# A change to a kernel

A Trainium2 kernel in Tile. Each change is traced through the code before it is run; then its result is given, and at the end why.

## The inputs

From the reference program:

~~~python
D_MODEL = 1024
BATCH = 1
SEQ = 1024
DEPTH = 2
GRID_W = 64
CTX_LEN = 256
HEAD_DIM = 64
A_HEADS = 8
A_KV_HEADS = 2
B_HEADS = 8
NB_KH_MAX = 8
NB_KW = 16
C_HEADS = 16
C_KV_HEADS = 2
C_WINDOW = 128
Q_BLOCK = 128
D_FF = 2816
CONV_W = 3
ROPE_THETA = 10000.0
LN_EPS = 1e-5
RMS_EPS = 1e-6
NEG = -1e30
DN_ALPHA = (2 * DEPTH) ** 0.25
DN_BETA = (8 * DEPTH) ** -0.25
N_EVEN = (DEPTH + 1) // 2
N_ODD = DEPTH // 2
A_Q = A_HEADS * HEAD_DIM
A_KV = A_KV_HEADS * HEAD_DIM
B_W = B_HEADS * HEAD_DIM
EVEN_IN = A_Q + 2 * A_KV + 3 * B_W
EVEN_MIX = A_Q + B_W
C_Q = C_HEADS * HEAD_DIM
C_KV = C_KV_HEADS * HEAD_DIM
ODD_IN = C_Q + 2 * C_KV
ODD_MIX = C_Q
kernel_name = 'hybrid_dit_gqa_natten_swa_convffn'
_drawn_inputs = setup_inputs
def setup_inputs(seed: int = 0) -> dict:
    key = jax.random.key(seed)
    ks = jax.random.split(key, 24)
    nrm = jax.random.normal
    f32 = jnp.float32
    return {
        'x': nrm(ks[0], (BATCH, SEQ, D_MODEL), f32),
        'c': nrm(ks[1], (BATCH, D_MODEL), f32),
        'ctx': nrm(ks[2], (BATCH, CTX_LEN, D_MODEL), f32),
        'c_ctx': nrm(ks[3], (D_MODEL,), f32),
        'ada_w': nrm(ks[4], (DEPTH, D_MODEL, 6 * D_MODEL), f32) * (0.5 * D_MODEL ** -0.5),
        'ada_b': nrm(ks[5], (DEPTH, 6 * D_MODEL), f32) * 0.02,
        'ln_g': 1.0 + 0.02 * nrm(ks[6], (DEPTH, 2, D_MODEL), f32),
        'ln_b': 0.02 * nrm(ks[7], (DEPTH, 2, D_MODEL), f32),
        'ev_w_in': nrm(ks[8], (N_EVEN, D_MODEL, EVEN_IN), f32) * D_MODEL ** -0.5,
        'ev_w_out': nrm(ks[9], (N_EVEN, EVEN_MIX, D_MODEL), f32) * (EVEN_MIX ** -0.5 * DN_BETA),
        'ev_q_gain': 1.0 + 0.02 * nrm(ks[10], (N_EVEN, HEAD_DIM), f32),
        'ev_k_gain': 1.0 + 0.02 * nrm(ks[11], (N_EVEN, HEAD_DIM), f32),
        'ev_rpb': 0.5 * nrm(ks[12], (N_EVEN, B_HEADS, 2 * NB_KH_MAX - 1, 2 * NB_KW - 1), f32),
        'od_w_in': nrm(ks[13], (N_ODD, D_MODEL, ODD_IN), f32) * D_MODEL ** -0.5,
        'od_w_out': nrm(ks[14], (N_ODD, ODD_MIX, D_MODEL), f32) * (ODD_MIX ** -0.5 * DN_BETA),
        'od_sink': nrm(ks[15], (N_ODD, C_HEADS), f32),
        'ffn_w_up': nrm(ks[16], (DEPTH, D_MODEL, 2 * D_FF), f32) * D_MODEL ** -0.5,
        'ffn_conv_w': nrm(ks[17], (DEPTH, CONV_W, 2 * D_FF), f32) * CONV_W ** -0.5,
        'ffn_conv_b': 0.02 * nrm(ks[18], (DEPTH, 2 * D_FF), f32),
        'ffn_w_down': nrm(ks[19], (DEPTH, D_FF, D_MODEL), f32) * (D_FF ** -0.5 * DN_BETA),
    }
def setup_inputs(seed=0):
    import zlib
    import numpy as np
    out = dict(_drawn_inputs(seed))
    spreads = {}
    factors = {'ctx': 5.948,
     'ada_b': 6.028,
     'ev_q_gain': 8.0,
     'ev_k_gain': 8.0,
     'ev_rpb': 42.631,
     'od_sink': 42.365,
     'ffn_conv_b': 8.0}
    for name, (base, spread) in spreads.items():
        noise = np.random.default_rng([zlib.crc32(name.encode()), seed]).standard_normal(out[name].shape)
        drawn = base * np.exp(spread * noise) if base else spread * noise
        out[name] = __import__('jax').numpy.asarray(drawn.astype(out[name].dtype))
    for name, factor in factors.items():
        out[name] = (out[name] * factor).astype(out[name].dtype)
    return out
~~~

## The kernel

This version passes the check below. Parts that the changes do not touch are left out, as marked.

~~~python
import math
from contextlib import ExitStack
import concourse.bass as bass
import concourse.tile as tile
from concourse import mybir
from concourse.masks import make_identity
from concourse._compat import with_exitstack
F = mybir.dt.float32
R = mybir.dt.float32r
AF = mybir.ActivationFunctionType
ALU = mybir.AluOpType
AX = mybir.AxisListType
PSUM = bass.MemoryType.PSUM
D = 1024
KT = 8
NLAT = 8
# ... lines 17 to 28 left out
def f32(ap):
    return ap.bitcast(F)
class Kern:
    def __init__(self, ctx, tc, io, upto=99, dbg=None):
        self.ctx, self.tc, self.nc, self.io = ctx, tc, tc.nc, io
        self.upto, self.dbg = upto, dbg or {}
        self.n = 0
# ... lines 36 to 38 left out
    def pool(self, name, bufs=1, side=None, space=None):
# ... lines 40 to 42 left out
        return self.tc.tile_pool(
            name=self.nm(name), bufs=bufs, side=side, reuse_waits="tile", **kw
        )
    def t(self, pool, shape, tag, dt=F, bufs=None):
        kw = {} if bufs is None else {"bufs": bufs}
        return pool.tile(shape, dt, tag=tag, name=self.nm(tag), **kw)
# ... lines 49 to 59 left out
        self.ident = self.t(cst, [128, 128], "ident")
# ... lines 61 to 74 left out
        for nm, sh in (
            ("qA", [4, 128, 2, TALL]), ("kA", [1, 128, 2, TALL]), ("vA", [TALL, 2, HD]),
            ("qB", [4, 128, 2, TALL]), ("kB", [4, 128, 2, TALL]), ("vB", [TALL, 8, HD]),
            ("yT0", [D, TALL]), ("x1", [TLAT, D]), ("x1c", [TCTX, D]),
            ("xnc", [TCTX, D]), ("x2", [TLAT, D]), ("ada", [2, 2, 6, D]), ("adp", [6, 128, D]),
            ("qC0", [4, 128, 2, TLAT]), ("qC1", [4, 128, 2, TLAT]), ("kC", [1, 128, 2, TALL]), ("vC", [TALL, 2, HD]),
# ... lines 81 to 110 left out
    def cols_late(self, tp, ppool, rows, tag, pool=None, bufs=1):
# ... lines 112 to 125 left out
    def cols(self, tp, ppool, rows, tag, pool=None, bufs=1):
# ... lines 127 to 181 left out
    def ada_items(self, tp, bank, jobs, W=256, nraw=1, nacc=2):
# ... lines 183 to 254 left out
        ps = bank()
# ... lines 256 to 278 left out
        ps = bank()
# ... lines 280 to 286 left out
    def mod_cols(self, tp, pp, lg, lb, mods, tag):
        nc = self.nc
        rows = [self.row128(lg), self.row128(lb)]
# ... lines 290 to 303 left out
    def stats(self, st, s6):
        nc = self.nc
        mv = self.t(st, [128, 2], "mv", bufs=3)
        nc.vector.bn_aggr(mv, s6.rearrange("p a b -> p (a b)"))
        rs = self.t(st, [128, 1], "rs", bufs=3)
        nc.gpsimd.tensor_scalar(rs, mv[:, 1:2], LN_EPS, 1.0, ALU.add, ALU.mult)
        nc.gpsimd.tensor_tensor(rs, rs, self.mhalf[:, :1], ALU.pow)
        return mv, rs
    def ln(self, st, z, s6, both):
        nc = self.nc
        mv, rs = self.stats(st, s6)
        n = 512 if both else D
        if both:
            nm = self.t(st, [128, 1], "nm")
# ... lines 318 to 322 left out
    def build_hT(self, st, pp, xn, ab, hi, lo, bufs=2, tags=("tr", "tr"), eng=None,
                 qs=(0, 1)):
        nc = self.nc
        for q in qs:
            ps = self.t(pp, [128, 512], tags[q]).rearrange("p (j t) -> p j t", j=4)
            for j in range(4):
                k = 4 * q + j
                nc.tensor.transpose(
                    ps[:, j, :], xn[:, k * 128 : (k + 1) * 128], self.ident
                )
            sg = self.t(st, [128, 4, 128], "hst", bufs=bufs)
            for j in range(4):
                k = 4 * q + j
                nc.scalar.activation(
                    sg[:, j, :], ps[:, j, :], AF.Identity,
                    bias=ab[:, 1, k : k + 1], scale=ab[:, 0, k : k + 1],
                )
            h, l, s = hi[:, 4 * q : 4 * q + 4], lo[:, 4 * q : 4 * q + 4], sg
            nc.vector.tensor_copy(h, s)
            (eng or nc.gpsimd).tensor_sub(l, s, f32(h))
    def mm3(self, ps, lh, ll, rh, rl, first, last):
        nc = self.nc
        nc.tensor.matmul(ps, lh, rh, start=first, stop=False)
        nc.tensor.matmul(ps, lh, rl, start=False, stop=False)
        nc.tensor.matmul(ps, ll, rh, start=False, stop=last)
    def prod_tok(self, pp, hT, t, ws, n):
        hi, lo, o = hT(t)
        ps = self.t(pp, [128, 512], "mm")
# ... lines 351 to 388 left out
    def hi_lo(self, st, ps, m, n, tag, scale=None):
# ... lines 390 to 399 left out
    def put_T(self, st, pp, src, nh, dst, t, scale=None):
        nc = self.nc
        m = nh // 2
        ps = self.t(pp, [128, 4, 128], "tr")
# ... lines 404 to 413 left out
    def l0_project(self):
# ... lines 415 to 417 left out
        H = [
# ... lines 419 to 423 left out
        xs = io["x"].rearrange("(r s c) d -> s r c d", r=16, s=8, c=8)
# ... lines 425 to 443 left out
        st = e1.enter_context(self.pool("st"))
# ... lines 445 to 452 left out
        def group(i, k):
# ... lines 454 to 459 left out
            nc.scalar.activation(
                sg[:, :n], ps[:, :n], AF.Identity,
                bias=m0[:, 0, k, v : v + 1], scale=m0[:, 1, k, v : v + 1],
            )
            hi = H[i][0][:, k].rearrange("p (j t) -> p j t", t=128)
            lo = H[i][1][:, k].rearrange("p (j t) -> p j t", t=128)
# ... lines 466 to 476 left out
        for nm, g in (("q", gq), ("k", gk)):
# ... lines 478 to 537 left out
        late = []
# ... lines 539 to 666 left out
    def smax1(self, sp, P, n, negm, nsink=None):
# ... lines 668 to 677 left out
    def pipeline(self, slices):
        fifo, late, pend = [], [], []
# ... lines 680 to 684 left out
        def take(pop, chunk, keep):
            flush(keep)
            n = 0
            while fifo and pop > 0:
# ... lines 689 to 691 left out
                w, first, last, bank = fifo.pop(0)
# ... lines 693 to 726 left out
    def pv4_banks(self, tp, pt, O, P, cols, vv, vts, dst, sp, queue):
        nc = self.nc
        m = len(cols)
        def bank(i):
# ... lines 731 to 739 left out
            def late():
                for a in range(2):
                    nc.tensor.matmul(
                        O[a * HD : (a + 1) * HD], vv[:, vts[i], :],
                        pT[:, a * 256 : (a + 1) * 256], start=(i == 0), stop=(i == m - 1),
                        skip_group_check=True,
                    )
                if i == m - 1:
                    y = self.t(sp, [128, 2, 128], "y", bufs=3)
                    nc.scalar.copy(y.rearrange("p a b -> p (a b)"), O)
                    queue.dma_start(dst, y)
            return late
        return [(1, i == 0, i == m - 1, lambda i=i: bank(i)) for i in range(m)]
    def pv2_banks(self, tp, pt, box, o, po, P, cols, v_of, vts, first, last, done):
        nc = self.nc
        m = len(cols)
        def bank(i):
# ... lines 757 to 767 left out
            def late():
                if i == 0 and first:
                    box["O"] = self.t(po, [128, 512], "pv")
                O = box["O"][:, o : o + 128]
                for x in range(n):
                    for a in range(2):
                        s = 2 * x + a
                        nc.tensor.matmul(
                            O[a * HD : (a + 1) * HD], v_of(a, vts[i + x]),
                            pT[:, s * 128 : (s + 1) * 128],
                            start=(i + x == 0), stop=(i + x == m - 1),
                            skip_group_check=True,
                        )
                if i + 2 >= m and last:
                    done()
# ... lines 783 to 789 left out
    def attn_ab(self):
        with ExitStack() as es:
            Pp = es.enter_context(self.pool("aP", bufs=8, side="right"))
            tp = es.enter_context(self.pool("aT", bufs=9, side="right"))
            sp = es.enter_context(self.pool("asm", bufs=2, side="right"))
# ... lines 795 to 800 left out
            sb, first, bias = self.slices_b(pools, es, eb)
# ... lines 802 to 808 left out
    def groups_a(self, pools):
        nc, d = self.nc, self.d
        Pp, tp, sp, ps, pt, po = pools
        kp, qp = self.ak, self.aq
        if True:
            kvs, qb = {}, {}
            def group(kv, t, first):
# ... lines 816 to 828 left out
                def ctx_part():
                    kk = kvs[kv][0]
                    qs = qb[kv, t - t % 2]
# ... lines 832 to 852 left out
                def lat_part(j):
                    kk = kvs[kv][0]
                    qs = qb[kv, t - t % 2]
# ... lines 856 to 898 left out
    def slices_b(self, pools, es, eb):
        nc, d, io = self.nc, self.d, self.io
        Pp, tp, sp, ps, pt, po = pools
# ... lines 902 to 935 left out
        def bias(j, a):
# ... lines 937 to 946 left out
        def unit(j, gs, box):
            kk, qs = hd[j]["k"], hd[j]["q"]
# ... lines 949 to 969 left out
            lo, hi = max(g - 1, 0), min(g + 2, NLAT)
# ... lines 971 to 988 left out
        def banks(j, gs, box):
# ... lines 990 to 1007 left out
            lo, hi = max(g - 1, 0), min(g + 2, NLAT)
# ... lines 1009 to 1083 left out
    def out_project(self, w_out, yT, order, xsrc, gate_of, finish, st, wx, pp,
# ... lines 1085 to 1100 left out
        for t in order:
# ... lines 1102 to 1120 left out
            s6 = self.t(st, [128, 2, 6], "s6", bufs=3)
# ... lines 1122 to 1146 left out
    def open_h2(self, name, n, side="right", off=0, pad=0):
# ... lines 1148 to 1150 left out
    def l0_out(self, h2l, h2c, pu):
        nc, io, d = self.nc, self.io, self.d
        with ExitStack() as es:
# ... lines 1154 to 1167 left out
            xs = io["x"].rearrange("(r s c) d -> s r c d", r=16, s=8, c=8)
# ... lines 1169 to 1173 left out
            def finish(t, xn):
                if t < NLAT:
                    self.build_B(st, pt, xn, self.m1[0], h2l, t, d["T0"], nc.gpsimd)
                    dst = xd[t]
                else:
                    o = slice((t - 8) * 128, (t - 7) * 128)
                    hi, lo = (v[:, :, o] for v in h2c)
                    self.build_hT(st, pt, xn, self.m1[1], hi, lo, bufs=3)
                    dst = d["x1c"][o, :]
                nc.gpsimd.dma_start(dst, xn)
            def first_up():
                W = self.early = {}
# ... lines 1186 to 1207 left out
    def ctx_up(self, pu, ws, h):
        T = h[0].shape[2]
        ps = self.t(pu, [128, 2, T], "u")
# ... lines 1211 to 1217 left out
    def ffn(self, pu0, h, xsrc, gate_row, norm, W, dT, finish):
        nc, io = self.nc, self.io
        T = h[0].shape[2]
        nt = T // 128
        NP = NF // 2
# ... lines 1223 to 1229 left out
        with ExitStack() as es, self.tc.manual_schedule(engines=every):
# ... lines 1231 to 1235 left out
            pd = es.enter_context(self.pool("fd", space=PSUM))
# ... lines 1237 to 1240 left out
            u, rows, raws, gts, wd, gb, make = W["u"], {}, {}, {}, {}, [], {}
            def row(f):
                rows[f] = self.t(raw, [128, D], "raw")
                nc.sync.dma_start(rows[f], dn[:, f, :])
# ... lines 1245 to 1261 left out
            for f in range(1, NP + 2):
# ... lines 1263 to 1283 left out
                new = []
# ... lines 1285 to 1333 left out
    def build_B(self, st, pp, xn, ab, B, t, dT, queue):
# ... lines 1335 to 1338 left out
        for q in range(2):
# ... lines 1340 to 1346 left out
            for j in range(4):
                k = 4 * q + j
                nc.scalar.activation(
                    s[:, j, :], ps[:, j, :], AF.Identity,
                    bias=ab[:, 1, k : k + 1], scale=ab[:, 0, k : k + 1],
# ... lines 1352 to 1368 left out
    def build_B1(self, st, pp, xn, ab, B, t, dT):
# ... lines 1370 to 1373 left out
        for q in range(2):
# ... lines 1375 to 1381 left out
            for j in range(4):
                k = 4 * q + j
                nc.scalar.activation(
                    s[:, j, :], ps[:, j, :], AF.Identity,
                    bias=ab[:, 1, k : k + 1], scale=ab[:, 0, k : k + 1],
# ... lines 1387 to 1430 left out
    def first_parts(self, l):
        def f():
            W = self.all_parts(self.up_raws(l, 0))
            self.early = (W, self.up_raws(l, 1))
# ... lines 1435 to 1443 left out
    def up_parts(self, raws):
# ... lines 1445 to 1448 left out
        def half(i, v):
# ... lines 1450 to 1481 left out
    def load_T(self, tp, stage, dT, m, off):
        nc = self.nc
        h, lo = (self.at(tp, (4, 512), f"T{m}{x}", o, o) for x, o in (("h", off), ("l", 0)))
        rs = [stage(c) for c in range(2)]
        n, J = dT.shape[2], dT.shape[4]
        part = [(0, 0, n // 2), (1, n // 2, n - 1), (1, n - 1, n)]
        def rows(c, a, b):
            if J == 128 and b == n:
                return self.tlast[m].unsqueeze(1)
            r = rs[c].rearrange("p a k j -> p (a k j)").rearrange(
                "p (t k j) -> p t k j", k=4, j=J
            )
            return r[:, a - c * n // 2 : b - c * n // 2]
# ... lines 1495 to 1503 left out
    def ffn2(self, l, B, hps, T, dT, xsrc, gate_row, view, begin, finish, norm, jobs=(),
# ... lines 1505 to 1507 left out
        NP = NF // 2
        E = mybir.EngineType
        every = {E.PE, E.Activation, E.DVE, E.Pool, E.SP}
        with ExitStack() as es:
# ... lines 1512 to 1546 left out
            def centre(u, f):
                cv = self.t(up, [128, TLAT], "cv", bufs=2)
                nc.scalar.activation(
                    cv, u, AF.Identity, bias=cc[3][:, f : f + 1], scale=cc[1][:, f : f + 1]
                )
                return cv
            def sides(cv, u, f):
                n = TLAT - 1
                for o, i, x in ((1, 0, 0), (0, 1, 2)):
                    nc.vector.scalar_tensor_tensor(
                        cv[:, o : o + n], u[:, i : i + n], cc[x][:, f : f + 1],
                        cv[:, o : o + n], ALU.mult, ALU.add,
                    )
            class conv:
                def __init__(s, ua, ug, p):
                    s.u, s.p = (ua, ug), p
# ... lines 1563 to 1575 left out
            class none:
# ... lines 1577 to 1579 left out
            if pre:
                W = early[0][0]
# ... lines 1582 to 1692 left out
        with ExitStack() as es, self.tc.manual_schedule(engines=every):
            zp = es.enter_context(self.pool("fz"))
            gp[0] = es.enter_context(self.pool("fgs", bufs=2 * last + 2 - len(share[1])))
            pd = es.enter_context(self.pool("fd", space=PSUM))
            z = [self.t(zp, [128, D], f"z{t}") for t in range(NLAT)]
            s6 = [self.t(zp, [128, 2, 6], f"s6{t}") for t in range(NLAT)]
            gate = self.t(zp, [128, D], "gate")
            def mm(i, t, ps):
                w, x = ga[i][t // 4], wd[i]
                c = slice((t % 4) * 128, (t % 4) * 128 + 128)
                self.mm3(ps, w[:, 0, c], w[:, 1, c], x[:, 0], x[:, 1],
                         i % NP == 0, i % NP == NP - 1)
            def add(n, t, tt):
                s = slice(n * 512, (n + 1) * 512)
                nc.vector.tensor_add(z[t][:, s], z[t][:, s], tt)
                nc.vector.bn_stats(s6[t][:, n], z[t][:, s])
            es2 = ExitStack()
            rp[:] = [es2.enter_context(self.pool("fr", bufs=6, side="right"))]
            with ExitStack() as e2:
                tp = e2.enter_context(self.pool("ft", side="right"))
                gb = [self.t(tp, [128, D], f"gb{x}") for x in range(2)]
                def rows(t):
                    nc.sync.dma_start(z[t], xsrc(t))
                def scale(t):
                    nc.vector.tensor_mul(z[t], z[t], gb[0])
                    nc.vector.tensor_add(z[t], z[t], gb[1])
                bank = [self.t(pd, [128, 512], f"d{t}") for t in range(NLAT)]
                side = self.ada_ahead(tp, jobs[10:], nc.gpsimd)
                tts = []
                for i in range(NP):
                    for j in range(4 if i == 0 else i + last, i + last + 1):
                        load(j)
                    if i == 1:
                        for x, row in zip(gb, norm):
                            self.bcast(x, row)
                        self.bcast(gate, gate_row)
                    if 2 <= i < 2 + NLAT:
                        rows(i - 2)
                    for t in range(NLAT):
                        mm(i, t, bank[t])
                        if i == NP - 1:
                            tts.append(self.t(tp, [128, 512], "tt", bufs=NLAT))
                            nc.vector.tensor_mul(tts[t], bank[t], gate[:, :512])
                    if i == 2:
                        for x in gb:
                            nc.vector.tensor_scalar(x, x, ALPHA, None, ALU.mult)
                    if 4 <= i < 4 + NLAT:
                        scale(i - 4)
                    if i:
                        next(side, None)
                bank = [self.t(pd, [128, 512], f"d{t}") for t in range(NLAT)]
                for i in range(NP, NP + 4):
                    load(i + last)
                    for t in range(NLAT):
                        mm(i, t, bank[t])
                    next(side, None)
                    for t in (2 * (i - NP), 2 * (i - NP) + 1):
                        add(0, t, tts[t])
                for _ in side:
                    pass
            for i in range(NP + 4, 2 * NP - last):
                load(i + last)
                for t in range(NLAT):
                    mm(i, t, bank[t])
# ... lines 1757 to 1782 stand in the diff
        HF = NF // 4
        def load(tag, i, n):
            r = self.t(tp, [128, 512], tag)
            nc.sync.dma_start(r, w[:, f + i * HF, n * 512 : (n + 1) * 512])
            return r
        def sub(o, x, y, i):
            nc.vector.tensor_sub(o, x, y)
            nc.gpsimd.dma_start(V[i * HF + f], o)
        for f in range(HF):
# ... lines 1792 to 1806 left out
    def ffn7(self, l, B, hps, T, dT, xsrc, gate_row, view, begin, finish, norm,
# ... lines 1808 to 1810 left out
        NP = NF // 2
# ... lines 1812 to 1814 left out
        with ExitStack() as es:
# ... lines 1816 to 1836 left out
            def raw():
                rp.append(rp.pop(0))
                return self.t(rp[0], [128, 2, 512], "raw")
            def load(j):
# ... lines 1841 to 1850 left out
                for i, w in enumerate(self.split([r[:, i] for i in range(m)], 512)):
                    wd[s + i] = w
                if j < 3:
                    for i, w in enumerate(self.split([g[:, i] for i in range(m)], 512)):
# ... lines 1855 to 1864 left out
            def centre(tag, u, f):
                cv = self.t(up, [128, TLAT], tag)
                nc.scalar.activation(
                    cv, u, AF.Identity, bias=cc[3][:, f : f + 1], scale=cc[1][:, f : f + 1]
                )
                return cv
            def sides(cv, u, f):
                n = TLAT - 1
                for o, i, x in ((1, 0, 0), (0, 1, 2)):
                    nc.vector.scalar_tensor_tensor(
                        cv[:, o : o + n], u[:, i : i + n], cc[x][:, f : f + 1],
                        cv[:, o : o + n], ALU.mult, ALU.add,
# ... lines 1877 to 1879 left out
            half = {}
            class conv:
                def __init__(s, ua, ug, i):
                    s.u, s.i, s.p = (ua, ug), i, ORDER[i]
# ... lines 1884 to 1893 left out
                def store(s):
                    f, x = s.i // 2, s.a
                    nc.vector.tensor_mul(x, x, s.g)
                    if s.i % 2 == 0:
                        half["k"] = x
# ... lines 1899 to 1902 left out
                    k = half["k"]
                    nc.vector.tensor_add(k[:, 512:], k[:, 512:], x[:, 512:])
                    put(0, f, k[:, 512:])
                def mix(s):
                    f, x, k = s.i // 2, s.a, half["k"]
# ... lines 1908 to 1915 left out
            class none:
# ... lines 1917 to 1919 left out
            if pre:
                W = early[0][0]
# ... lines 1922 to 2033 left out
        with ExitStack() as es, self.tc.manual_schedule(engines=every):
            zp = es.enter_context(self.pool("fz"))
            gp[0] = es.enter_context(self.pool("fgs", bufs=6))
            pd = es.enter_context(self.pool("fd", space=PSUM))
            z = [self.t(zp, [128, D], f"z{t}") for t in range(NLAT)]
            s6 = [self.t(zp, [128, 2, 6], f"s6{t}") for t in range(NLAT)]
# ... lines 2040 to 2044 left out
            gb = [self.t(gbp, [128, D], f"gb{x}") for x in range(2)]
            rp[:] = [fr]
            X, Y = ([self.t(pd, [128, 512], f"d{x}{t}") for t in range(4)] for x in "xy")
            banks = (Y, X, X, Y, Y, X, Y)
            NS = 7 * HF
            last = 9
            def mm(i, t):
                q, f = divmod(i, HF)
                c = slice(t * 128, t * 128 + 128)
                for k, (a, b) in enumerate(((0, 0), (0, 1), (1, 0))):
                    nc.tensor.matmul(
                        banks[q][t], ga[i][:, a, c], wd[i][:, b],
                        start=q < 2 and f + k == 0, stop=f == HF - 1 and k == 2,
                        skip_group_check=True,
                    )
            def evict(t, n, ps, v=None):
# ... lines 2061 to 2068 left out
                nc.vector.bn_stats(s6[t][:, n], z[t][:, s])
            def scale(t):
                nc.vector.tensor_mul(z[t], z[t], gb[0])
                nc.vector.tensor_add(z[t], z[t], gb[1])
            def end(t):
                finish(t, z[t], s6[t])[0]()
            jobs = {}
            def job(i, f, *a):
                jobs.setdefault(i, []).append(lambda: f(*a))
            def start():
                for x, row in zip(gb, norm):
                    self.bcast(x, row)
                self.bcast(gate, gate_row)
            def alpha():
                for x in gb:
                    nc.vector.tensor_scalar(x, x, ALPHA, None, ALU.mult)
# ... lines 2085 to 2088 left out
            for t in range(NLAT):
                job(8 + 3 * t, lambda t: nc.sync.dma_start(z[t], xsrc(t)), t)
                job((20 + 3 * t) if t < 4 else (46 + 2 * (t - 4)), scale, t)
            job(16, alpha)
            job(36, begin, es, pd)
# ... lines 2094 to 2103 left out
            for i in range(NS - last):
# ... lines 2105 to 2109 left out
                for t in range(4):
                    mm(i, t)
                for f in jobs.pop(i, ()):
                    f()
            assert not jobs and 2 * ahead > NS
            for t in range(4):
                for i in range(NS - last, NS):
                    mm(i, t)
                evict(4 + t, 0, Y[t])
                end(4 + t)
    def scale_rows(self, x, dr, g, b):
        nc = self.nc
        nc.vector.tensor_mul(x, x, g)
        nc.vector.tensor_add(x, x, b)
        nc.gpsimd.dma_start(dr, x)
    def l1_project(self, H, abc, wkv, kv):
        nc, io, d = self.nc, self.io, self.d
        with ExitStack() as es:
# ... lines 2128 to 2136 left out
            nc.vector.tensor_scalar(snk, snk, -1.0, None, ALU.mult)
# ... lines 2138 to 2141 left out
            def hT(t):
                if t < NLAT:
                    return H["l"][0], H["l"][1], t * 128
                return H["c"][0], H["c"][1], (t - 8) * 128
            gb, xs = {}, {}
            def load_rows(t):
                if t == 0:
                    for n in ("ln_g", "ln_b"):
                        gb[n] = self.t(st, [128, 512], n)
                        self.bcast(gb[n], io[n][0, 1, :512])
                if t < NLAT:
                    x = self.t(self.raw, [128, D], "raw")[:, :512]
                    xs[t] = x, d["x2"][t * 128 : (t + 1) * 128, :512]
                    nc.sync.dma_start(*xs[t])
            def ev_kv(t, ps):
                self.put_v(st, ps[:, 128:256], 2, d["vC"][t * 128 : (t + 1) * 128])
                k = self.t(st, [128, 512], "q", bufs=3)
                r = H["r"] if t < 2 else rp
                if t < NLAT:
                    self.rope(st, ps, 2, r[:, t, 0:HD], r[:, t, HD:], k[:, :128])
                else:
                    nc.scalar.copy(k[:, :128], ps[:, :128])
                return lambda: self.put_T(st, pt, k, 2, d["kC"], t)
            def ev_q(h0):
                def ev(t, ps):
# ... lines 2167 to 2171 left out
                    if h0:
                        load_rows(t + 1)
                        self.scale_rows(*xs.pop(t), gb["ln_g"], gb["ln_b"])
# ... lines 2175 to 2186 left out
                yield
                for _ in self.ada_sum(
                    st, lambda: self.t(pa, [128, 512], "small"), acc, 1, 0, part, o, 512
                ):
                    yield
            def products(t, ws, n, evac):
                hi, lo, o = hT(t)
                ps = self.t(pp, [128, 512], "mm")
                for k in range(KT):
                    self.mm3(
# ... lines 2197 to 2205 stand in the diff
                s6 = self.t(st, [128, 2, 6], "s6c")
                for i in range(2):
                    nc.vector.bn_stats(s6[:, i, :], xc[:, i * 512 : (i + 1) * 512])
                mv, rs = self.stats(st, s6)
                nm = self.t(st, [128, 1], "nmc")
                nc.vector.tensor_scalar(nm, mv[:, 0:1], rs, -1.0, ALU.mult, ALU.mult)
                nc.scalar.activation(xc, xc, AF.Identity, bias=nm, scale=rs)
                return xc
            def turn_c(t, xc):
                hi, lo = (v[:, :, t * 128 : (t + 1) * 128] for v in H["c"])
                self.build_hT(st, pt, xc, abc, hi, lo, bufs=2, eng=nc.vector)
            late, xc, sums = [], {}, {}
            warm = self.t(st, [128, 1], "warm")
            def sum_load(t):
                if t < NLAT:
                    sums[t] = sum_rows(t)
# ... lines 2222 to 2233 stand in the diff
                    sum_load(t + 1)
                    if t in (2, 3):
                        xc[t - 2] = rows_c(t - 2)
                    products(t, wq, 512, ev_q(0))
                    if t in (3, 4):
                        turn_c(t - 3, xc[t - 3])
                    next(sums[t])
                    for _ in sums.pop(t - 1, ()):
                        pass
                    if t == 5:
                        for c in (8, 9):
                            products(c, wkv, 256, ev_kv)
                        wq2 = self.load_in(w, 512, 512, nc.vector, range(4))
                wq2 += self.load_in(w, 512, 512, nc.vector, range(4, KT))
                self.ckv = {0: self.load_kvC(self.ck, 0)}
                load_rows(0)
                for t in range(NLAT):
                    products(t, wq2, 512, ev_q(512))
                    if t == 0:
                        for _ in sums.pop(NLAT - 1):
                            pass
                    if t == 3:
                        self.cqb = {(0, 0, 0): self.load_qC(self.cq, 0, 0, 0)}
                        a = d["ada"]
                        self.m3 = self.mod_cols(
                            st, pa, io["ln_g"][1, 0], io["ln_b"][1, 0],
# ... lines 2260 to 2263 left out
                self.q_last = late.pop()
                for f in late:
                    f()
    def load_kvC(self, kp, kv):
        d = self.d
        return (
            self.load_k(kp, d["kC"][0, kv * HD : (kv + 1) * HD]),
            self.load_v(kp, d["vC"][:, kv]),
        )
    def load_qC(self, qp, kv, t, b):
        return self.load_q(
            qp, self.d[f"qC{kv}"][2 * b : 2 * b + 2, :, :, t * 128 : t * 128 + 256]
        )
    def attn_c(self):
        nc, d, io = self.nc, self.d, self.io
        self.mix = (4, 10)
        with self.eC as es:
# ... lines 2281 to 2284 left out
            sp = es.enter_context(self.pool("csm", bufs=2, side="right"))
# ... lines 2286 to 2288 left out
            def row():
                return self.t(Pp, [128, 641], "P")[:, :512]
            def turn_last():
                ps = self.t(pt, [128, 512], "T").rearrange("p (j t) -> p j t", j=4)
                for j in range(4):
                    nc.tensor.transpose(
                        ps[:, j], self.q_last[:, j * 128 : (j + 1) * 128], self.ident
                    )
                dv = d["qC1"].rearrange("j p l t -> l p j t")
                for l, v in enumerate(self.hi_lo(self.ring, ps, 4, 128, "w", HD ** -0.5)):
                    nc.sync.dma_start(dv[l][:, :, TLAT - 128 :], v)
            xs, gb = {}, []
            def x_load(t):
                if t == 0:
# ... lines 2303 to 2310 stand in the diff
                    io["w_out1"], i // 2, i % 2, row()
# ... lines 2312 to 2321 stand in the diff
            def group(kv, t, b):
                lo, hi = max(t - 1, 0), min(t + 2, NLAT)
                o = 640 if t == 0 else 0
                n = 256 + (hi - lo) * 128
                h0 = kv * 8 + b * 4
                ts = slice(t * 128, (t + 1) * 128)
                box = {}
                def load():
                    if t == 0 and b == 0 and kv not in kvs:
                        kvs[kv] = self.load_kvC(kp, kv)
                    if t % 2 == 0 and (kv, t, b) not in qb:
                        qb[kv, t, b] = self.load_qC(qp, kv, t, b)
                def scores():
# ... lines 2335 to 2337 left out
                    def unit(j):
                        def f():
                            if j == 0:
                                negm[0] = self.t(sp, [128, 4], "nm", bufs=3)
                            kk, vv = kvs[kv]
                            qs = qb[kv, t - t % 2, b]
                            s = [self.t(ps, [128, 1024], "S") for _ in range(2)]
                            for c, k in (
                                (slice(256, 512), slice(TLAT, TALL)),
                                (slice(512, 256 + n), slice(lo * 128, hi * 128)),
                            ):
                                self.qk_pair(
                                    [x[:, c] for x in s], qs[:, j], kk, qt, k
                                )
                            for a in range(2):
                                h = 2 * j + a
                                p = self.t(Pp, [128, 641], "P")
                                nc.vector.tensor_tensor_reduce(
                                    p[:, :n], s[a][:, 256 : 256 + n], msk[:, o : o + n], -1.0,
                                    snk[:, h0 + h : h0 + h + 1], ALU.add, ALU.min,
                                    negm[0][:, h : h + 1],
                                )
                                P.append(p)
                                self.smax1(
                                    sp, p, n, negm[0][:, h : h + 1], snk[:, h0 + h : h0 + h + 1]
                                )
# ... lines 2364 to 2367 left out
                def values():
                    return self.pv4_banks(
                        tp, pt, O[:, t % 2 * 256 : t % 2 * 256 + 256], box["P"], [128 * i for i in range(n // 128)], kvs[kv][1],
                        [8, 9] + list(range(lo, hi)),
                        d["yT1"][h0 * 64 : h0 * 64 + 256, ts].rearrange(
                            "(a p) t -> p a t", p=128
                        ), sp, nc.scalar if t >= 6 else nc.sync,
                    )
                return load, scores
            with self.manual_pe():
                self.pipeline(self.slices([
                    group(kv, t + i, b) for t in range(0, NLAT, 2)
                    for kv in range(2) for b in range(2) for i in range(2)
                ], side))
    def l1_out(self, h2l, px):
        nc, io, d = self.nc, self.io, self.d
        with ExitStack() as es:
# ... lines 2385 to 2393 left out
            def rows(name):
                return lambda t: d[name][t * 128 : (t + 1) * 128, :]
            def finish(t, xn):
                self.build_B1(st, pt, xn, ab, h2l, t, d["T1"])
                nc.gpsimd.dma_start(rows("x3")(t), xn)
# ... lines 2399 to 2416 left out
            self.out_project(
                io["w_out1"], d["yT1"], list(range(8)),
                rows("x2"), lambda t: gate, finish, st, wx, pp,
                after=first_x, last=rest, mid=weights,
            )
    def run(self):
# ... lines 2423 to 2429 left out
        def rows(name):
            return lambda t: d[name][t * 128 : (t + 1) * 128, :]
# ... lines 2432 to 2439 left out
        box, H, HP = {}, {}, []
        def finish_c(st, z):
            for t in range(2):
                nc.gpsimd.dma_start(rows("xnc")(t), z[t])
        norm = (io["ln_g"][0, 0], io["ln_b"][0, 0])
        hT, T = self.ffn(pu0, h2c, rows("x1c"), a[0, 1, 5], norm, self.early, d["T0"], finish_c)
        hps = [hl, hT]
        hc.__exit__(None, None, None)
        pu.__exit__(None, None, None)
        def begin_l(es, pd):
            p, H["l"] = self.open_h2("h1l", TLAT)
            HP.append(p)
            HP.append(self.pool("rp0", side="right"))
            H["r"] = self.t(HP[-1].__enter__(), [128, 2, 128], "rp")
# ... lines 2454 to 2473 stand in the diff
            if i == 0:
                for k in (0, 4):
                    wraw.append(self.t(self.raw, [128, 4, 256], "raw"))
                    nc.sync.dma_start(wraw[-1], wv[:, k : k + 4, 1024:1280])
            for r in (wraw[0][:, :2], wraw[0][:, 2:]) if i == 0 else (wraw[1][:, 2 * i - 2 : 2 * i],):
                (w2,) = self.split([r], 512)
                v = w2.rearrange("p l (k n) -> p l k n", n=256)
                wkv.extend((v[:, 0, k], v[:, 1, k]) for k in range(2))
# ... lines 2482 to 2488 stand in the diff
                         *wkv[k], k == 0, k == KT - 1)
            nc.scalar.copy(kv[t], ps[:, :256])
        def view0(u, h):
            return u.rearrange("p (h r s c) -> p h s r c", h=2, r=8, s=8)[:, h]
        def view1(u, h):
            return u[:, h * 512 : (h + 1) * 512]
        self.ffn2(0, h2l, hps, T, d["T0"], rows("x1"), a[0, 0, 5], view0, begin_l, finish_l, norm,
                  jobs=[(1, p, 0, o) for p in (2, 3, 4, 5) for o in range(0, D, 256)], early=self.early, ahead=ahead, fill=fill)
        p, H["c"] = self.open_h2("h1c", TCTX)
        HP.append(p)
# ... lines 2499 to 2502 left out
        self.l1_project(H, self.m2[1], wkv, kv)
# ... lines 2504 to 2515 left out
        def begin_o(es, pd):
# ... lines 2517 to 2521 left out
        def finish_o(t, z, s6):
            st = box["st"]
            mv, rs = self.stats(st, s6)
            def norm_t():
                nc.vector.scalar_tensor_tensor(
                    z, z, mv[:, 0:1], box["g"], ALU.subtract, ALU.mult
                )
                nc.vector.scalar_tensor_tensor(z, z, rs, box["b"], ALU.mult, ALU.add)
                q = nc.gpsimd if t < 4 else nc.sync
                q.dma_start(io["out"][t * 128 : (t + 1) * 128, :], z)
            return norm_t, None
        self.ffn7(1, h2l, [hl, pxc], {}, d["T1"], rows("x3"), a[1, 0, 5], view1, begin_o, finish_o,
# ... lines 2534 to 2559 left out
def _constants():
# ... lines 2561 to 2575 left out
    rs = np.clip(r - 4, 0, 8)
    row = (r[None, :] >= rs[:, None]) & (r[None, :] < rs[:, None] + 8)
    mb = [row] * 3
    for s in range(3):
        dx = (8 * (s - 1) + c)[None, :] - c[:, None]
        mb.append((dx >= -8) & (dx <= 7))
# ... lines 2582 to 2604 left out
def kernel(**inputs):
# ... lines 2606 to 2620 left out
    io["out"] = nc.dram_tensor("out_0_dram", (1024, 1024), F, kind="ExternalOutput").ap()
# ... lines 2622 to 2625 left out
~~~

## The check

Each version is built for the chip and then run in the instruction-level simulator with its race detector on. The run must end, and the outputs must be finite and agree with the reference within bounds. A version can fail by a data race, a semaphore race, a deadlock, NaN or inf, wrong values, a read of memory that it has not written, or a refusal by the build. The simulator fills memory that was never written with NaN and refuses most reads of bytes that still belong to an earlier tile. Tile gives a tile its slot at its first write; tiles of one tag take their slots in the order in which the code first writes them, while other ready work may be reordered; a deadlock over slots is found when the kernel is built. The race detector takes semaphore waits and drains, with what follows from them, as order. Queue order serves between TensorE's matmuls and transposes, except in the row-tile case below; on another engine it does not order a compute instruction's write after an earlier compute instruction's read, whatever the distance. It also counts as data races, when nothing orders them, two engines on one PSUM bank and 32-partition quadrant, reads included; two matmuls from different row tiles of one tiling mode into one bank and quadrant; and two Pool instructions in which different Q7 cores both read or both write the same 16 partitions, the cores being counted from each operand's start partition. A wait on an engine's compute instruction covers its earlier compute instructions. Most reads of SBUF or PSUM bytes last written under another tensor's name are refused, padding included.

## Change 1, to the kernel above

~~~diff
--- before.py
+++ after.py
@@ -1757,26 +1757,40 @@
             es2.close()
             begin(es, pd)
             tp2 = es.enter_context(self.pool("ft2", bufs=2))
-            late = []
             ahead(0)
+            F = [None] * NLAT
+            half = 2 * NP - last + last // 2
             for t in range(NLAT):
                 if t in (4, 6):
                     ahead(t // 2 - 1)
-                for i in range(2 * NP - last, 2 * NP):
+                for i in range(2 * NP - last, half):
+                    mm(i, t, bank[t])
+                if t > 1:
+                    F[t - 2].turn(t - 2)
+                if t > 0:
+                    F[t - 1].scale()
+                if t > 1:
+                    F[t - 2].cast(0)
+                for i in range(half, 2 * NP):
                     mm(i, t, bank[t])
                 tt = self.t(tp2, [128, 512], "tt")
                 nc.vector.tensor_mul(tt, bank[t], gate[:, 512:])
                 add(1, t, tt)
-                norm_t, new = finish(t, z[t], s6[t])
-                old = late.pop(0) if len(late) > 1 else lambda q: None
-                old(0)
-                norm_t()
-                old(1)
-                late.append(new)
-            for i, f in enumerate(late):
-                fill(i, self.t(pd, [128, 512], f"d{i}"))
-                f(0)
-                f(1)
+                F[t] = finish(t, z[t], s6[t])
+                if t > 1:
+                    F[t - 2].cast(1)
+            def d(i):
+                return self.t(pd, [128, 512], f"d{i}")
+            fill(0, d(0))
+            F[6].turn(2)
+            F[7].scale()
+            F[6].cast(0)
+            F[6].cast(1)
+            fill(1, d(1))
+            fill(2, d(4))
+            F[7].turn(5)
+            F[7].cast(0)
+            F[7].cast(1)
     def mix_down(self, tp, l):
         nc, V = self.nc, self.d["V"]
         w = self.io["down"][l].rearrange("(f p) n -> p f n", p=128)
@@ -2197,9 +2211,9 @@
                         ps[:, :n], hi[:, k, o : o + 128], lo[:, k, o : o + 128],
                         ws[k][0][:, :n], ws[k][1][:, :n], k == 0, k == KT - 1,
                     )
-                late.append(evac(t, ps))
                 if len(late) > 2:
                     late.pop(0)()
+                late.append(evac(t, ps))
             def rows_c(t):
                 xc = self.t(self.raw, [128, D], "raw")
                 nc.sync.dma_start(xc, d["xnc"][t * 128 : (t + 1) * 128, :])
@@ -2222,12 +2236,11 @@
                     next(sums[t])
             E = mybir.EngineType
             with self.tc.manual_schedule(engines={E.PE, E.DVE}):
-                for t in range(NLAT):
-                    if t < 2:
-                        late.append(ev_kv(t, kv[t]))
-                    else:
-                        products(t, wkv, 256, ev_kv)
-                    if t == 1:
+                for t in range(3):
+                    late.append(ev_kv(t, kv[t]))
+                for t in range(3, NLAT):
+                    products(t, wkv, 256, ev_kv)
+                    if t == 3:
                         wq = self.load_in(w, 0, 512, nc.vector)
                 sum_load(0)
                 for t in range(NLAT):
@@ -2303,8 +2316,9 @@
                     for n in ("ln_g", "ln_b"):
                         gb.append(self.t(sp, [128, 512], n, bufs=1))
                         self.bcast(gb[-1], io[n][0, 1, 512:])
-                xs[t] = self.t(sp, [128, 512], "xs"), d["x2"][t * 128 : (t + 1) * 128, 512:]
+                xs[t] = row(), d["x2"][t * 128 : (t + 1) * 128, 512:]
                 nc.sync.dma_start(*xs[t])
+                self.scale_rows(*xs[t], *gb)
             side = {1: turn_last, 4: lambda: self.out_rows(io["w_out1"], 2)}
             for i in range(4):
                 side[12 + 3 * i] = lambda i=i: self.out_weight(
@@ -2312,10 +2326,9 @@
                 )
             def out_first():
                 self.out_y(d["yT1"], 0, [row(), row()])
-            for t in range(NLAT):
-                side[5 + 3 * t] = lambda t=t: x_load(t)
-                side[7 + 3 * t] = lambda t=t: self.scale_rows(*xs.pop(t), *gb)
-            side[27] = out_first
+            for t, g in enumerate((6, 8, 10, 14, 17, 20, 23, 25)):
+                side[g] = lambda t=t: x_load(t)
+            side[28] = out_first
             msk, snk = self.msnk
             kvs, qb = self.ckv, self.cqb
             O = self.t(po, [128, 512], "pv")
@@ -2454,20 +2467,41 @@
             nc.sync.dma_start(H["r"], io["rope1"][:, :2])
             box["st"] = es.enter_context(self.pool("finl"))
             box["pd"] = pd
-        def finish_l(t, z, s6):
-            mv, rs = self.stats(box["st"], s6)
-            def norm_t():
-                nm = self.t(box["st"], [128, 1], "nmr", bufs=3)
-                nc.vector.tensor_scalar(nm, mv[:, 0:1], rs, -1.0, ALU.mult, ALU.mult)
-                nc.scalar.activation(z, z, AF.Identity, bias=nm, scale=rs)
-            def late(q):
-                hi, lo = (v[:, :, t * 128 : (t + 1) * 128] for v in H["l"])
-                b = min(t, NLAT - 2) + q
-                self.build_hT(box["st"], box["pd"], z, self.m2[0], hi, lo,
-                              tags=(f"d{b}",) * 2, eng=nc.vector, qs=(q,))
+        kern = self
+        class finish_l:
+            def __init__(s, t, z, s6):
+                s.t, s.z = t, z
+                s.mv, s.rs = kern.stats(box["st"], s6)
+            def scale(s):
+                nm = kern.t(box["st"], [128, 1], "nmr", bufs=3)
+                nc.vector.tensor_scalar(nm, s.mv[:, 0:1], s.rs, -1.0, ALU.mult, ALU.mult)
+                nc.scalar.activation(s.z, s.z, AF.Identity, bias=nm, scale=s.rs)
+            def turn(s, b):
+                s.h = []
+                for q in range(2):
+                    ps = kern.t(box["pd"], [128, 512], f"d{b + q}")
+                    ps = ps.rearrange("p (k t) -> p k t", k=4)
+                    s.h.append(kern.t(box["st"], [128, 4, 128], "hst", bufs=2))
+                    for j in range(4):
+                        k = 4 * q + j
+                        nc.tensor.transpose(
+                            ps[:, j], s.z[:, k * 128 : (k + 1) * 128], kern.ident
+                        )
+                    for j in range(4):
+                        k = 4 * q + j
+                        nc.scalar.activation(
+                            s.h[q][:, j], ps[:, j], AF.Identity,
+                            bias=kern.m2[0][:, 1, k : k + 1],
+                            scale=kern.m2[0][:, 0, k : k + 1],
+                        )
+            def cast(s, q):
+                hi, lo = (
+                    v[:, 4 * q : 4 * q + 4, s.t * 128 : (s.t + 1) * 128] for v in H["l"]
+                )
+                nc.vector.tensor_copy(hi, s.h[q])
+                nc.vector.tensor_sub(lo, s.h[q], f32(hi))
                 if q == 1:
-                    nc.sync.dma_start(rows("x2")(t), z)
-            return norm_t, late
+                    nc.sync.dma_start(rows("x2")(s.t), s.z)
         wraw, wkv, kv = [], [], []
         def ahead(i):
             wv = io["w_in1"].rearrange("(k p) n -> p k n", p=128)
@@ -2482,7 +2516,7 @@
         def fill(t, ps):
             if t == 0:
                 sb = self.t(self.ring, [128, 2, 512], "w")
-                kv.extend(sb[:, i, :256] for i in range(2))
+                kv.extend(sb[:, i, o : o + 256] for o in (0, 256) for i in range(2))
             (hi, lo), o = H["l"], t * 128
             for k in range(KT):
                 self.mm3(ps[:, :256], hi[:, k, o : o + 128], lo[:, k, o : o + 128],
~~~

### Trace

1. The diff, hunk by hunk.
 - ffn2 tail: second-half matmuls for `bank[t]` split at `half`. `finish` now returns an object with `turn`, `scale`, `cast`, spread over iterations t, t+1, t+2. Touches PSUM tags d0..d7, "hst" (2 slots), "mv"/"rs"/"nmr" (3 each) and "tt". `fill` is now called three times, with d0, d1, d4.
 - `products`: the pop of `late` moves ahead of the append.
 - l1_project: `ev_kv` for t = 0..2 comes from `kv`, products start at 3, and `load_in` moves to t == 3.
 - attn_c: x rows go into "P" tiles, scaled in the same side job; the side slots are renumbered.
 - run: class `finish_l`; `kv` grows from two slices to four.

2. ffn2 banks. Trip t=0: matmuls on d0, gate multiply, `F[0]`. Trip t=1: matmuls on d1, `F[0].scale()`. Trip t=2: `F[0].turn(0)` takes d0 and d1, both last read by `nc.vector.tensor_mul(tt, bank[t], ...)` in trips 0 and 1. Trip t=5: `F[3].turn(3)` takes d3 and d4; d3 last served q=1 of `F[2].turn(2)`, whose activations were written in trip 4. Trip t=7: `F[5].turn(5)` takes d5 and d6. The open group is always on d{t}, a different bank, so a transpose clears none of its written-bits. The Trainium skill says that clear covers one 2 KiB bank only.

3. Does `F[t-2].turn` read a scaled z? `F[t-1].scale()` in trip t means z[t-2] was scaled in trip t-1. `F[6].scale()` runs in trip 7, before `F[6].turn(2)`; `F[7].scale()` stands before `F[7].turn(5)`. After the loop, d0, d2/d3, d1, d4, d5/d6 all hold old tiles whose readers are written earlier. This closes on those lines.

4. Can the two "hst" slots deadlock under `manual_schedule(engines=every)`? In trip t, `turn` takes both, `cast(0)` frees one and `cast(1)` the other, before trip t+1 takes them. At the tail, `F[6].cast(0)` and `F[6].cast(1)` precede `F[7].turn(5)`. Every slot wait points backwards in program order, so there is no cycle. "mv" of t is read last in trip t+1, so two of three slots are live.

5. `fill`. `o in (0, 256) for i in range(2)` gives kv[0]=sb[:,0,0:256], kv[1]=sb[:,1,0:256], kv[2]=sb[:,0,256:512]. Each is written by `nc.scalar.copy(kv[t], ps[:, :256])`, t=0,1,2, before l1_project. `fill(2)` reads H["l"] columns 256..383, cast in trip 4. `ahead(2)` at t=6 has extended wkv to 8 entries. kv[3] is never used.

6. Name shadowing: `F = [None] * NLAT` makes F local to ffn2. `self.t` takes its default from the module's F, and no printed line of ffn2 uses F as a dtype; some of its lines are left out. `finish_l` closes over `kern`, `box`, `rows` and `H`, and `f32` uses the module's F.

7. `late` counts. Old rule: append, then pop if length exceeds 2, so two entries stay after each call. New rule: pop if length exceeds 2, then append, so three stay. Start: `late` = [k0,k1,k2]. products(3): pop k0, append: [k1,k2,k3]. Do three "q" slots suffice? After the pop two are pending and the new one is the third, so yes.

8. What must have left `late` before some reader? ev_kv returns `lambda: self.put_T(st, pt, k, 2, d["kC"], t)`, so the kC write is deferred until the pop. Its reader is `self.ckv = {0: self.load_kvC(self.ck, 0)}`, which calls `self.load_k(kp, d["kC"][0, kv * HD : (kv + 1) * HD])`, with no cut on tokens, so all TALL = 1280 columns are handed over.

9. The sequence by hand. After the kv loop: [k5,k6,k7]. First wq loop: products(0): [k6,k7,q0]; 1: [k7,q0,q1]; 2: [q0,q1,q2]; 3: [q1,q2,q3]; 4: [q2,q3,q4]; 5: [q3,q4,q5]. In trip t == 5 `for c in (8, 9): products(c, wkv, 256, ev_kv)` gives [q4,q5,k8], then [q5,k8,k9]. products(6): pop q5, [k8,k9,q6]. products(7): pop k8, [k9,q6,q7]. The loop ends with k9 still pending.

10. The same count under the old rule. After 5: [q4,q5]; after 8: [q5,k8]; after 9: [k8,k9]; after 6: [k9,q6]; after 7: [q6,q7]. There k9 was popped before `load_kvC`. The old margin was exactly zero entries, and the new rule keeps one more.

11. Does anything between call k9? After the loop come `wq2 += self.load_in(...)`, then `self.ckv = ...`, then `load_rows(0)`. The next pop is in `products(0, wq2, ...)`. So the load of kC is traced before `put_T(..., d["kC"], 9)`. Tile records dependencies from traced order: the load gets no edge from that write, and the later write only waits for the load. No schedule can put the bytes there first.

12. Which bytes? kC columns 1152..1279, context tokens 128..255, for kv head 0. "kC" is a DRAM tensor of its own name in the list, separate from "kA" and "kB", and the only printed writer of token tile 9 is that put_T. The vC part is safe, since `self.put_v` runs at once inside ev_kv. The missing keys are used: `(slice(256, 512), slice(TLAT, TALL))` in attn_c multiplies columns 1024..1279 for every group with kv = 0.

13. Is that a race? Tile orders the later write after the load, so the accesses are ordered the wrong way round rather than unordered. The load itself fetches never-written memory, which the simulator holds as NaN.

14. attn_c. Side keys 6, 8, 10, 14, 17, 20, 23, 25 miss 1, 4, 12, 15, 18, 21 and 28. `row()` gives a 512-wide view of a "P" tile, loaded, scaled and stored in one job, so its readers are all written at once. `gb` is filled at t == 0, before the first scale. The "P" slot count is in left-out lines.

15. Weighing. The ffn2 rearrangement, the kv slices and the side jobs close on printed lines. The `late` change leaves k9 undelivered on every schedule when kC is loaded for kv 0. The forecast is a read of memory never written, the K columns of context tile 9; NaN in the scores would be its next symptom.

Verdict before the run: it reads memory that it has not written, or goes out of bounds (chance of passing: 4 in 100).

### Result

The version produced NaN or inf.

~~~text
NonfiniteError: kC_25_93 has 16384 nan elements, 10%
~~~

## Trying a fix

Steps 8 to 12 found this fault: the kv 0 load of `kC_25_93` covers 64 rows, 2 parts and 1280 tokens, so token tile 9 is 64 × 2 × 128 = 16384 elements, 10%. The deferred `put_T` of tile 9 must be popped before `load_kvC`.

~~~diff
--- before.py
+++ after.py
@@ -2259,4 +2259,5 @@
                         wq2 = self.load_in(w, 512, 512, nc.vector, range(4))
                 wq2 += self.load_in(w, 512, 512, nc.vector, range(4, KT))
+                late.pop(0)()
                 self.ckv = {0: self.load_kvC(self.ck, 0)}
                 load_rows(0)
~~~

`late` is [k9, q6, q7] there, so the added pop writes the last missing kC tile before the load is traced. `products(0, wq2, ...)` then finds two entries, pops none and appends; three remain, as the change intends, and the "q" slots suffice. The transposes of k9 only move ahead of one product, with little slot risk. The NaN stopped the comparison, so a race or wrong value elsewhere could still show. Chance of passing: 87 in 100.

The patched version passed the check.

The pass confirms that the load of kC for kv 0 now finds token tile 9 written; it was not run on a chip. The patch cures the fault and keeps the three-entry rule. In traced order the transposes of k9 now stand before the matmuls of `products(0, wq2, ...)` instead of behind them. Loading after that product, in its `t == 0` branch, would be another place to mend (not run). No hunk was tested alone.

## Why change 1 failed

Tile takes dependencies from traced order, so a deferred write whose closure is still in `late` does not exist for a load traced before it. The check adds that never-written memory holds NaN. Before the change, `products(7, wq, ...)` popped k9, because only two entries remained after each call. A chip would be harmed too: by the code's order the load takes whatever DRAM held (not run).

The trace in hindsight. The cause was found, but the symptom ranked first was not the one reported: step 15 forecast "a read of memory never written" and called NaN "its next symptom", while the checker reported NaN in kC itself. Steps 8 to 11 decided it, and their queue counts hold on a recount.

Step 4 is false in "two of three slots are live": `F[t - 1].scale()` comes before `F[t] = finish(...)`, so one earlier "mv" at most is unread by trace order, and none when the new one is written. Step 2 is loose in "The open group is always on d{t}": the groups on d{t} to d7 are all open in trip t, since each `bank[t]` gets its last matmuls in its own trip. Its conclusion stands, because `F[t - 2].turn(t - 2)` takes d{t-2} and d{t-1}, whose groups are closed.

Step 6 (other lines of ffn2) and step 14 ("P" slots) rested on left-out lines, so step 15 is false in saying that the ffn2 rearrangement and the side jobs "close on printed lines". The patched version keeps those changes and passes, which settles them for the simulator.

To carry over. When a change alters how long deferred writes stay in a queue, or moves a load of what they write, replay the queue up to each load of the tensor it writes, and check that the last needed write has been popped by then.
